# A change to a kernel

A Trainium2 kernel in Tile. Each change is traced through the code before it is run; then its result is given, and at the end why.

## The inputs

From the reference program:

~~~python
D_MODEL = 1024
BATCH = 1
SEQ = 2048
DEPTH = 1
CHUNK = 64
N_META = 16
D_MIX = D_MODEL
HEAD_DIM = 64
LRU_WIDTH = D_MIX // 4
LRU_HEADS = LRU_WIDTH // HEAD_DIM
CONV_A = 4
LRU_C = 8.0
FOX_WIDTH = D_MIX // 2
FOX_HEADS = FOX_WIDTH // HEAD_DIM
Q_BLOCK = 128
RWKV_WIDTH = D_MIX - LRU_WIDTH - FOX_WIDTH
RWKV_HEADS = RWKV_WIDTH // HEAD_DIM
W_RANK = 64
A_RANK = 64
G_RANK = 128
V_RANK = 32
GN_EPS = 64e-5
A_COLS = 2 * LRU_WIDTH
B_COLS = 3 * FOX_WIDTH + FOX_HEADS
C_COLS = 3 * RWKV_WIDTH + W_RANK + A_RANK + G_RANK
D_IN = A_COLS + B_COLS + C_COLS
C_SPLITS = (RWKV_WIDTH, 2 * RWKV_WIDTH, 3 * RWKV_WIDTH, 3 * RWKV_WIDTH + W_RANK, 3 * RWKV_WIDTH + W_RANK + A_RANK)
D_FF = 2816
CONV_F = 3
EPS = 1e-6
kernel_name = "hybrid_lru_fox_rwkv7_stream_block"
~~~

The reference program's inputs, by name, type and shape:

~~~text
x: float32 [1, 2048, 1024]
meta_tokens: float32 [16, 1024]
norm_mix_pre: float32 [1, 1024]
norm_mix_post: float32 [1, 1024]
norm_ffn_pre: float32 [1, 1024]
norm_ffn_post: float32 [1, 1024]
w_in: float32 [1, 1024, 3080]
w_out: float32 [1, 1024, 1024]
lru_conv_w: float32 [1, 4, 256]
lru_conv_b: float32 [1, 256]
lru_gate_a_w: float32 [1, 4, 64, 64]
lru_gate_a_b: float32 [1, 256]
lru_gate_x_w: float32 [1, 4, 64, 64]
lru_gate_x_b: float32 [1, 256]
lru_lambda: float32 [1, 256]
fox_f_bias: float32 [1, 8]
rwkv_mu: float32 [1, 1024]
rwkv_w0: float32 [1, 256]
rwkv_w_up: float32 [1, 64, 256]
rwkv_a0: float32 [1, 256]
rwkv_a_up: float32 [1, 64, 256]
rwkv_g_up: float32 [1, 128, 256]
rwkv_v0: float32 [0, 256]
rwkv_v_down: float32 [0, 256, 32]
rwkv_v_up: float32 [0, 32, 256]
rwkv_k_k: float32 [1, 256]
rwkv_k_a: float32 [1, 256]
rwkv_r_k: float32 [1, 4, 64]
rwkv_ln_w: float32 [1, 256]
rwkv_ln_b: float32 [1, 256]
ffn_up: float32 [1, 1024, 5632]
ffn_conv: float32 [1, 3, 5632]
ffn_down: float32 [1, 2816, 1024]
~~~

## The kernel

This version passes the check below. Parts that the changes do not touch are left out, as marked.

~~~python
from contextlib import ExitStack, nullcontext
import concourse.bass as bass
import concourse.tile as tile
from concourse import mybir
from concourse.masks import make_identity
from concourse._compat import with_exitstack
F32 = mybir.dt.float32
F32R = mybir.dt.float32r
BF16 = mybir.dt.bfloat16
I32 = mybir.dt.int32
AF = mybir.ActivationFunctionType
ALU = mybir.AluOpType
# ... lines 13 to 15 left out
P = 128
D = 1024
KD = D // P
META = 16
SEQ = 2048
# ... lines 21 to 26 left out
NFF = FF // P
class Core:
    def __init__(self, tc, ctx):
        self.tc = tc
        self.nc = tc.nc
        self.ctx = ctx
        self.uid = 0
        nc = self.nc
        self.const = ctx.enter_context(tc.tile_pool(name="const", bufs=1))
        self.ident = self.const.tile([P, P], F32, name="ident")
# ... lines 37 to 43 stand in the diff
        return f"{s}_{self.uid}"
    def evac(self, out, src):
        self.flip ^= 1
        if self.flip:
            self.acted = self.nc.scalar.activation(out, src, AF.Copy)
        else:
            self.nc.vector.tensor_copy(out, src)
    def row_bcast(self, vec, name):
        n = vec.shape[0]
        t = self.const.tile([P, n], F32, name=name)
        self.nc.sync.dma_start(t[:], vec.rearrange("(o n) -> o n", o=1).broadcast_to([P, n]))
        return t
RSQRT_SEED = float(0x5F3759DF)
def rsqrt(nc, y, x, t, each=None):
    stt = nc.vector.scalar_tensor_tensor
    nc.vector.tensor_scalar(y.bitcast(I32), x.bitcast(I32), -0.5, RSQRT_SEED, op0=ALU.mult, op1=ALU.add)
    for i in range(3):
        stt(t, y, -0.5, y, op0=ALU.mult, op1=ALU.mult)
        nc.vector.tensor_tensor(t, t, x, op=ALU.mult)
        if each is not None and i == 2:
# ... lines 64 to 88 left out
def rstd_of(core, v, src, width, junk):
    ss = v[:, 4:5]
    if core.root:
        half = width // 2
        sums = ss, v[:, 5:6]
        for i, acc in enumerate(sums):
            cs = slice(half * i, half * i + half)
            core.nc.scalar.activation(junk[:, cs], src[:, cs], AF.Square, accum_out=acc)
        return rstd_root(core, v, sums, width)
    core.nc.scalar.activation(junk, src, AF.Square, accum_out=ss)
    if core.power is not None:
        ms, y = v[:, 0:1], v[:, 2:3]
        core.nc.vector.tensor_scalar(ms, ss, 1.0 / width, EPS, op0=ALU.mult, op1=ALU.add)
        core.powered = core.nc.gpsimd.tensor_tensor(y, ms, core.power[: ms.shape[0], :], op=ALU.pow)
        return y
    return rstd_from(core.nc, v, ss, width, core.apart)
def norm_transpose(core, pools, psum, src, rows, gain, pieces, after=nullcontext):
# ... lines 106 to 111 stand in the diff
        rs = rstd_of(core, v[:rows], xt[:rows], D, junk[:rows])
    nc.vector.scalar_tensor_tensor(xt[:rows], xt[:rows], rs, gain[:rows], op0=ALU.mult, op1=ALU.mult)
    transpose_split(core, psum, xt, rows, pieces)
def transpose_split(core, psum, xt, rows, pieces):
    nc = core.nc
    for k0 in range(0, KD, 4):
        ps = psum.tile([P, 4, P], F32, tag="mm", name=core.n("pst"))
        for k in range(4):
            nc.tensor.transpose(
                ps[:, k, :rows], xt[:rows, (k0 + k) * P : (k0 + k + 1) * P], core.ident[:rows, :rows]
            )
# ... lines 123 to 130 stand in the diff
    load_parts(core, raws, src, hi[:], lo[:])
    return hi, lo
def load_parts(core, raws, src, hi, lo, behind=()):
    pool, tag, bufs = raws
    raw = pool.tile(list(hi.shape), F32, tag=tag, name=core.n("raw"), bufs=bufs)
    core.loaded = core.nc.sync.dma_start(raw[:], src)
    with ExitStack() as order:
        for ins in behind:
            order.enter_context(core.tc.issue_after(ins.ins))
        core.rounded = core.nc.scalar.activation(hi, raw[:], AF.Copy)
    core.nc.vector.tensor_tensor(lo, raw[:], hi, op=ALU.subtract)
# ... lines 142 to 145 left out
def w_in_tokens(part):
    tiles = [(0, META)] + [(META + P * i, P) for i in range(SEQ // P)]
    cuts = ((0, 4, 7), (7, 10, 13), (13, 15, 17))[part]
    return [tiles[a:e] for a, e in zip(cuts, cuts[1:])]
def w_in_norm(core, pools, psum, x, meta, gain, part):
    blocks = []
    for b, tl in enumerate(w_in_tokens(part)):
        t0 = tl[0][0]
        n = sum(r for _, r in tl)
        hi = pools["xn"].tile([P, KD, n], F32R, tag=f"xh{b}", name=core.n("xh"))
        lo = pools["xn"].tile([P, KD, n], F32R, tag=f"xl{b}", name=core.n("xl"))
        blocks.append((t0, n, tl, hi, lo))
    def tile(block, s, rows):
        t0, _, _, hi, lo = block
        src = meta if s < META else x[s - META : s - META + rows, :]
        late = part == 1 and (s, rows) not in blocks[0][2][:2]
        after = (lambda: core.tc.issue_after(core.rounded.ins)) if late else nullcontext
        norm_transpose(core, pools, psum, src, rows, gain, [(hi, lo, s - t0, 0, rows)], after)
    core.unturned = []
    for block in blocks:
        for s, rows in block[2]:
            if part == 0 and block is blocks[1]:
                core.unturned.append((block, s, rows))
            else:
                tile(block, s, rows)
    core.turn_tile = lambda: tile(*core.unturned.pop(0))
# ... lines 172 to 184 stand in the diff
        core.turns += part == 2
        pl, tags = (pools["nt"], ("nt_x", "nt_x")) if core.turns % 4 > 1 else (pools["w"], ("wh", "wl"))
        pair = [pl.tile([P, KD, P], F32R, tag=tag, name=core.n(s)) for s, tag in zip(("wh", "wl"), tags)]
    for t, kept in zip(pair, w_in_kept(scr, c0)):
        t = t[:].rearrange("p k c -> p (k c)").bitcast(F32)
        core.loaded = core.nc.sync.dma_start(*((kept, t) if part == 0 else (t, kept)))
    return pair
def w_in_step(core, pools, psum, weights, block, kind, c0, scr):
    nc = core.nc
    wh, wl = weights
    st = pools["st"]
    t0, n, tl, hi, lo = block
    ps = psum.tile([P, 512], F32, tag="mm", name=core.n("psp"))
    for k in range(KD):
        mm3(nc, ps[:, :n], wh[:, k], wl[:, k], hi[:, k], lo[:, k], k == 0, k == KD - 1)
    if kind in ("q", "k"):
        sc = 0.125 if kind == "q" else 1.0
        r0 = c0 - (512 if kind == "q" else 1024)
        oh = st.tile([P, 400], F32R, tag="sth", name=core.n("sth"))
        ol = st.tile([P, 400], F32R, tag="stl", name=core.n("stl"))
        core.acted = nc.scalar.activation(oh[:, :n], ps[:, :n], AF.Copy, scale=sc)
        nc.vector.scalar_tensor_tensor(ol[:, :n], ps[:, :n], sc, oh[:, :n], op0=ALU.mult, op1=ALU.subtract)
        nc.sync.dma_start(scr[kind + "h"][r0 : r0 + P, t0 : t0 + n], oh[:, :n].bitcast(F32))
        nc.sync.dma_start(scr[kind + "l"][r0 : r0 + P, t0 : t0 + n], ol[:, :n].bitcast(F32))
# ... lines 209 to 211 left out
    if kind != "v":
        r0 = c0 if kind == "a" else c0 - 2056 + A_ROWS
# ... lines 214 to 218 left out
        for i, (s, rows) in enumerate(tl):
# ... lines 220 to 234 left out
def w_in_gate(core, pools, psum, w_in, blocks, scr, part):
    nc = core.nc
    c0 = 2048
    home, tag = ("w", "wh") if part else ("us", "us")
    w = pools[home].tile([P, KD, P], F32R, tag=tag, name=core.n("fw"))
    flat, kept = w[:].rearrange("p k c -> p (k c)").bitcast(F32), w_in_kept(scr, 3 * D)[0]
    if part == 0:
        raw = pools["st"].tile([P, KD, 8], F32, tag="stv", name=core.n("fraw"))
        nc.sync.dma_start(raw[:], w_in[:, c0 : c0 + 8].rearrange("(k p) c -> p k c", p=P))
        nc.vector.memset(w[:].bitcast(F32), 0.0)
        nc.scalar.activation(w[:, :, 0:8], raw[:], AF.Copy)
        nc.vector.tensor_tensor(w[:, :, 32:40], raw[:], w[:, :, 0:8], op=ALU.subtract)
# ... lines 247 to 249 left out
    def products(t0, n, tl, hi, lo):
        ps = psum.tile([P, 512], F32, tag="mm", name=core.n("psf"))
        for k in range(KD):
            nc.tensor.matmul(ps[:, :n], w[:, k], hi[:, k], start=k == 0, stop=False)
            nc.tensor.matmul(ps[:, :n], w[:, k], lo[:, k], start=False, stop=k == KD - 1)
        a = pools["st"].tile([8, 400], F32, tag="sth", name=core.n("fa"))
        nc.scalar.activation(a[:, :n], ps[32:40, :n], AF.Copy)
# ... lines 257 to 260 left out
def w_in_part(core, pools, psum, w_in, blocks, scr, part):
    gate = w_in_gate(core, pools, psum, w_in, blocks, scr, part)
    units = [("c", 2056 + P * i) for i in range(8)] + [("a", P * i) for i in range(4)]
    units += [(s, c + P * i) for s, c in (("k", 1024), ("v", 1536), ("q", 512)) for i in range(4)]
    waiting = [None]
    def step(*args):
        after = w_in_step(core, pools, psum, *args, scr)
        if waiting[0]:
            waiting[0]()
        waiting[0] = after
# ... lines 271 to 277 stand in the diff
            gate(*block)
            yield i > 0
            for w, kind, c0 in firsts:
                step(w, block, kind, c0)
                if i == 0:
                    core.turn_tile()
                yield i > 0
            while core.unturned:
                core.turn_tile()
        del units[:2]
# ... lines 288 to 292 left out
    for kind, c0 in units[:-2]:
        w = w_in_weights(core, pools, w_in, c0, scr, part)
        for block in blocks:
            step(w, block, kind, c0)
            yield block is blocks[-1]
    last = [(w_in_weights(core, pools, w_in, c0, scr, part), kind, c0) for kind, c0 in units[-2:]]
    for block in blocks:
        for w, kind, c0 in last:
            step(w, block, kind, c0)
            yield kind == "q" and c0 == last[-1][2]
def scratch(tc, ctx, core):
    dr = ctx.enter_context(tc.tile_pool(name="scr", bufs=1, space=DRAM))
    scr = {
# ... lines 306 to 312 left out
        "mix": dr.tile([D, T], F32, name="scr_mix"),
        "h": dr.tile([T, D], F32, name="scr_h"),
        "ff": dr.tile([FF, SEQ], F32, name="scr_ff"),
        "part": dr.tile([SEQ, D], F32, name="scr_part"),
        "us": dr.tile([NFF, P, 4 * 512], F32, name="scr_us"),
        "wo": dr.tile([KD, 2, P, D], F32, name="scr_wo"),
        "wk": dr.tile([3 * D // P + 1, 2, P, D], F32, name="scr_wk"),
# ... lines 320 to 322 left out
        scr[s] = dr.tile([512, T], F32, name="scr_" + s)
# ... lines 324 to 332 left out
    core.future = c.tile([META, META], F32, name="future")
    core.futureb, core.identb = (c.tile([P, P], BF16, name=s) for s in ("futureb", "identb"))
# ... lines 335 to 340 left out
    core.ones_row = c.tile([1, P], F32, name="ones_row")
    nc.vector.memset(core.ones_row[:], 1.0)
    core.ccol = c.tile([P, NKT, NH], F32, name="ccol")
    nc.vector.memset(core.ccol[:], 0.0)
    core.cref = c.tile([P, NKT, NH], F32, name="cref")
    core.ncref = c.tile([1, NKT, NH], F32, name="ncref")
    core.ctail = c.tile([NH, META], F32, name="ctail")
    nc.vector.memset(core.ctail[:], 0.0)
    core.ones_col = c.tile([P, 1], F32R, name="ones_col")
    nc.vector.memset(core.ones_col[:].bitcast(F32), 1.0)
    core.ones_64 = c.tile([META, 64], F32, name="ones_64")
    nc.vector.memset(core.ones_64[:], 1.0)
    core.ones_8 = c.tile([NH, 1], F32, name="ones_8")
    nc.vector.memset(core.ones_8[:], 1.0)
def gate_block(core, R, f_bias, scr, tl):
    nc = core.nc
    t0, n = tl[0][0], sum(r for _, r in tl)
    if t0 == 0:
        core.fb = core.const.tile([NH, 1], F32, name="fb")
        nc.sync.dma_start(core.fb[:], f_bias.rearrange("(h o) -> h o", o=1))
# ... lines 361 to 367 stand in the diff
    nc.scalar.activation(a, a, AF.Ln, bias=1.0)
    nc.vector.tensor_scalar(x, x, core.fb[:], 0.0, op0=ALU.add, op1=ALU.min)
    nc.vector.tensor_tensor(x, x, a, op=ALU.subtract)
    o = META if t0 else 0
    call = R.t([NH, 512], "sq")[:, : o + n]
    c = call[:, o:]
    if o:
        nc.vector.tensor_copy(call[:, :o], core.ctail[:])
    nc.vector.tensor_tensor_scan(
# ... lines 377 to 380 left out
    nc.scalar.activation(ch, c, AF.Copy, scale=-1.0)
    nc.vector.scalar_tensor_tensor(cl, c, -1.0, ch, op0=ALU.mult, op1=ALU.subtract)
# ... lines 383 to 385 left out
    ps = R.pe()
# ... lines 387 to 391 left out
        ps = R.pe()
# ... lines 393 to 395 left out
    ps = R.pe()
# ... lines 397 to 401 left out
    nc.scalar.activation(core.ncref[:, js].rearrange("p j h -> p (j h)"), ps[0:1, :w], AF.Copy, scale=-1.0)
class Attn:
    ONES = 1
    def __init__(self, core, pool, psum, more, scr):
        self.core, self.pool, self.psum, self.more, self.scr = core, pool, psum, more, scr
# ... lines 407 to 431 left out
    def fixed(self, q, k, ones):
        if q is not None:
# ... lines 434 to 436 left out
        if k is not None:
# ... lines 438 to 457 left out
    def keys(self, h, nt):
        nc, scr = self.nc, self.scr
        n = META + P * (nt - 1)
# ... lines 461 to 477 left out
        def values():
            nc.sync.dma_start(v1[:, : nt - 1], scr["v"][: n - META, r].rearrange("(j p) d -> p j d", p=P))
            nc.sync.dma_start(v1[:META, nt - 1], scr["v"][n - META : n, r])
# ... lines 481 to 483 left out
        nc, core, scr = self.nc, self.core, self.scr
        k1, k2, v1 = keys
        r = slice(64 * h, 64 * h + 64)
        t0, n, ref = META + 512 * b, 512, 4 * b
# ... lines 488 to 499 left out
        for i, (qo, rows, prior) in enumerate(qt):
# ... lines 501 to 518 left out
        ps = self.mx()
# ... lines 520 to 532 left out
    def meta(self, pool):
        nc, core, scr = self.nc, self.core, self.scr
# ... lines 535 to 542 left out
        for t, r0, src in ((k2, 0, "kh"), (q3, 0, "qh"), (k1, 0, "kh"), (k1, 64, "kl"), (q1, 0, "qh"), (q1, 64, "qh"), (q2, 0, "ql")):
            nc.sync.dma_start(t[r0 : r0 + 64].bitcast(F32), heads(src))
# ... lines 545 to 550 left out
        ps = eight(self.mx(), META)
# ... lines 552 to 561 left out
        nc.vector.scalar_tensor_tensor(sh[:, 0], sh[:, 0], -1.0, ref, op0=ALU.mult, op1=ALU.subtract)
        tt(sh[:, 1], ref, col, op=ALU.subtract)
        yield
        ps = self.mx()
# ... lines 566 to 568 left out
        ps = eight(self.mx(), META)
# ... lines 570 to 594 left out
    def weights(self, h, b, keys, queries, fill):
        nc, core, scr = self.nc, self.core, self.scr
        k1, k2, v1 = keys
        q1, q2, bias = queries
        t0, n = META + 512 * b, 512
# ... lines 600 to 607 left out
        def group_scores(group):
            nonlocal done
            out = []
            for jj in range(0, len(group), 2):
# ... lines 612 to 615 left out
                for j, rows, c0, mw, mo in group[jj : jj + 2]:
                    w, ks = n - c0, P * j
                    ps = self.ps("sc", 2)
                    nc.tensor.matmul(ps[:rows, :w], k1[:, ks : ks + rows], q1[:, c0:n], start=True, stop=False)
                    self.scored = nc.tensor.matmul(
                        ps[:rows, :w], k2[:, ks : ks + rows], q2[:, c0:n], start=False, stop=True
# ... lines 622 to 631 left out
        def group_values(group, ps_, start, end):
# ... lines 633 to 636 left out
            for i, ((p, _), (j, rows, c0, mw, mo)) in enumerate(zip(ps_, group)):
                at = 64 * (i % 2)
                with core.tc.issue_after(self.scored.ins):
# ... lines 640 to 644 left out
                if i % 2 == 0 and i + 1 < len(group):
                    core.tc.add_manual_dep(
                        mm.ins, ps_[i + 1][1].ins.name,
# ... lines 648 to 663 left out
        def ending(po, acc):
            while len(self.later) > 8:
                self.later.pop(0)[2]()
            o, oh = self.t([64, 512], "o", bufs=4), self.t([64, 512], "oh")
            c1 = kt[1][2]
            nc.scalar.activation(oh[:, c1:n], po[64:128, c1:n], AF.Copy)
            if c1:
                nc.scalar.activation(o[:, :c1], po[0:64, :c1], AF.Copy)
# ... lines 672 to 677 left out
            def single():
                ps = self.mx()
                nc.tensor.matmul(ps[0:1, :n], core.ones_col[:].bitcast(F32), acc[:, :n], start=True, stop=True)
                core.acted = nc.scalar.activation(acc[0:1, :n], ps[0:1, :n], AF.Copy)
                queue.dma_start(scr["den"][h : h + 1, ts], acc[0:1, :n])
                queue.dma_start(dcol[:, :g], scr["den"][h, ts].rearrange("(p c) -> p c", c=g))
            def total():
                ah, al = (self.t([P, 512], "oh", F32R) for _ in range(2))
                core.acted = nc.scalar.activation(ah[:, :n], acc[:, :n], AF.Copy)
                nc.gpsimd.tensor_tensor(al[:, :n], acc[:, :n], ah[:, :n], op=ALU.subtract)
# ... lines 688 to 690 left out
                nc.scalar.activation(acc[0:1, :n], ps[0:1, :n], AF.Copy)
                queue.dma_start(scr["den"][h : h + 1, ts], acc[0:1, :n])
                queue.dma_start(dcol[:, :g], scr["den"][h, ts].rearrange("(p c) -> p c", c=g))
            def invert():
# ... lines 695 to 697 left out
                queue.dma_start(rb[0][:, :n], scr["rden"][h : h + 1, ts].broadcast_to([64, n]))
# ... lines 699 to 702 left out
            for d, f in zip(self.DELAYS, (single if queue is nc.gpsimd else total, invert, scale)):
# ... lines 704 to 716 left out
    def flush(self):
# ... lines 718 to 720 left out
        while self.loads:
            self.loads.pop(0)()
# ... lines 723 to 727 left out
    def tick(self):
        self.clock += 1
        while self.later and self.later[0][0] <= self.clock:
            with self.core.tc.issue_after(self.reduced.ins):
                self.later.pop(0)[2]()
        if self.clock % 2:
            with self.core.tc.issue_after(self.reduced.ins):
                next(self.beside, None)
    AHEAD = 2
    def run(self, pool, third):
        self.queue = self.nc.sync
        ready = []
        for half, bs in enumerate(((0, 1), (2, 3))):
            if half:
                self.rear(third, "k2_2")
                self.beside = self.meta(pool)
            for h in range(NH):
                self.wide = (half, h) >= WIDE
                keys = self.keys(h, 4 * bs[-1] + 5)
                for b in bs:
# ... lines 748 to 751 left out
                    if len(ready) == self.AHEAD:
                        self.weights(*ready.pop(0), fill)
# ... lines 754 to 768 left out
        while len(self.later) > 1:
            self.later.pop(0)[2]()
def columns(core, pool, psum, vecs, name, out=None):
    nc = core.nc
    total = sum(v.shape[0] for v in vecs)
    if out is None:
        out = core.const.tile([P, total], F32, name=name)
    at = 0
    rows = pool.tile([P, P], F32, tag="colrows", name=core.n("rows"))
    todo = list(vecs)
    done = 0
    while todo:
        v = todo.pop(0)
# ... lines 782 to 869 left out
class Rwkv:
# ... lines 871 to 876 left out
        self.core, self.pool, self.dpool, self.psum, self.epsum = core, pool, dpool, psum, epsum
        self.scr, self.k = scr, k
# ... lines 879 to 887 left out
        raw = self.t([P, 2, 260], "raw", bufs=2)[:, :, : c1 - c0]
# ... lines 889 to 892 left out
        raw = self.raw(C0R + row, c0 - 1, c0 + n)
# ... lines 894 to 902 left out
        c0 = PAD + self.start(b)
        nc, k, core = self.nc, self.k, self.core
# ... lines 905 to 921 left out
        for rows, s, out in ((slice(0, 64), "w0_h", sig), (slice(64, 128), "a0_h", av)):
# ... lines 923 to 932 left out
        rows = min(P, n)
        spans = [(q, p) for q in range(n // rows) for p in range(2)]
        ps = self.pe()
# ... lines 936 to 951 left out
        ps = both(self.pe())
# ... lines 953 to 982 left out
        ps = self.pe()[:, : 2 * n]
# ... lines 984 to 987 left out
    def chunks(self, b, nch, sg, rav, bk, wc, bon):
        nc, k, core = self.nc, self.k, self.core
# ... lines 990 to 995 left out
        for c0 in range(0, m2, 4):
# ... lines 997 to 1061 left out
        xt, xr, u1, x1 = (xu[:, i] for i in range(4))
# ... lines 1063 to 1084 left out
        ps = bank(32)
# ... lines 1086 to 1088 left out
        tt(u1, ps, m1.to_broadcast([P, m2, 32]), op=ALU.mult)
        yield
        ps = bank(32)
# ... lines 1092 to 1096 left out
        ps = bank(32)
# ... lines 1098 to 1104 left out
        ps = bank(32)
# ... lines 1106 to 1111 left out
        ps = bank(32)
# ... lines 1113 to 1118 left out
        ps = bank(64)
# ... lines 1120 to 1160 left out
        gain = self.ps().rearrange("p (c a t) -> p c a t", a=2, t=64)
# ... lines 1162 to 1188 left out
        mean, ss, r1, t0 = (sm[:R_, i] for i in range(4))
# ... lines 1190 to 1239 left out
        t0 = self.start(b) + a
# ... lines 1241 to 1286 left out
    t0 = max(0, Rwkv.start(b))
    n = min(T, Rwkv.start(b + 1)) - t0
    c0 = PAD + t0
# ... lines 1290 to 1304 left out
        ps = R.pe()
# ... lines 1306 to 1336 left out
        self.core, self.pools, self.wide, self.turn = core, pools, False, -1
# ... lines 1338 to 1345 left out
def w_out_split(core, pool, w_out, scr):
    for k in range(KD):
        raw = pool.tile([P, D], F32, tag="nt_x", name=core.n("raw"))
        with core.tc.issue_after(core.loaded.ins):
            core.nc.sync.dma_start(raw[:], w_out[k * P : (k + 1) * P, :])
        yield
        hi, lo = (pool.tile([P, D], F32R, tag="nt_x", name=core.n("wo")) for _ in range(2))
        with core.tc.issue_after(core.acted.ins):
            core.nc.scalar.activation(hi[:], raw[:], AF.Copy)
        core.nc.vector.tensor_tensor(lo[:], raw[:], hi[:], op=ALU.subtract)
        with core.tc.issue_after(core.loaded.ins):
            for i, t in enumerate((hi, lo)):
                core.nc.sync.dma_start(scr["wo"][k, i], t[:].bitcast(F32))
        yield
def w_out_load(core, pool, scr):
    nc = core.nc
    wh = pool.tile([P, KD, D], F32R, tag="woh", name="woh", bufs=1)
    wl = pool.tile([P, KD, D], F32R, tag="wol", name="wol", bufs=1)
# ... lines 1364 to 1367 left out
def w_out_tile(core, pool, psum, scr, w, x, meta, gain, s, rows, v, after=(), behind=()):
# ... lines 1369 to 1373 left out
    with ExitStack() as order:
        for ins in after:
            order.enter_context(core.tc.issue_after(ins.ins))
        load_parts(core, (pool, "wr", 1), mixed, mh[:, :, :rows], ml[:, :, :rows], behind)
    xt = pool.tile([P, D], F32, tag="wx", name=core.n("wx"))
    nc.sync.dma_start(xt[:rows], meta[s : s + rows, :] if s < META else x[s - META : s - META + rows, :])
    halves = []
    for c in range(2):
        ps = psum.next()
# ... lines 1383 to 1386 left out
    junk = pool.tile([P, D], BF16, tag="jk", name=core.n("jk"), bufs=1)
    add_normed(core, pool, halves, rows, gain, xt, [junk[:, 512 * c : 512 * c + 512] for c in range(2)])
    nc.sync.dma_start(scr["h"][s : s + rows, :], xt[:rows])
    return rstd_of(core, v[:rows], xt[:rows], D, junk[:rows]) if v is not None else None
def add_normed(core, pool, halves, rows, gain, x, junk):
# ... lines 1392 to 1396 left out
    if core.root:
        r1 = rstd_root(core, v[:rows], (s0, s1), D)
    else:
        nc.vector.tensor_tensor(s0, s0, s1, op=ALU.add)
        r1 = rstd_from(nc, v[:rows], s0, D, core.apart)
    for c in range(2):
        cs = slice(512 * c, 512 * c + 512)
        y = halves[c][:rows]
        nc.vector.scalar_tensor_tensor(y, y, r1, gain[:rows, cs], op0=ALU.mult, op1=ALU.mult)
        core.finished = nc.vector.tensor_tensor(x[:rows, cs], x[:rows, cs], y, op=ALU.add)
def add_scaled(core, pool, halves, gain, x, junk):
# ... lines 1408 to 1412 left out
    for c, y in enumerate(halves):
        nc.vector.tensor_tensor(y, y, gain[:, 512 * c : 512 * c + 512], op=ALU.mult)
    r1 = rstd_root(core, v, sums, D)
# ... lines 1416 to 1423 left out
HK = KD // 2
# ... lines 1425 to 1430 left out
def ffn_fetch(core, pool, scr, s, rows):
    xt = pool.tile([P, D], F32, tag="nt_x", name=core.n("xt"))
    t0 = s + META - HALO
    core.nc.sync.dma_start(xt[:rows], scr["h"][t0 : t0 + rows, :])
    return xt
def ffn_norm(core, psum, xt, s, rows, rs, gain, quarters, sup, after=nullcontext):
    nc = core.nc
    with after():
        nc.vector.scalar_tensor_tensor(xt[:rows], xt[:rows], rs[:rows], gain[:rows], op0=ALU.mult, op1=ALU.mult)
    for half in range(2):
        ps = psum.tile([P, 4, P], F32, tag="mm", name=core.n("pst"))
        for k in range(HK):
            k0 = P * (HK * half + k)
            nc.tensor.transpose(ps[:, k, :rows], xt[:rows, k0 : k0 + P], core.ident[:rows, :rows])
# ... lines 1445 to 1458 left out
def ffn_sums(core, q, after=nullcontext):
    q["t3"] = q["b0"]
    for k in range(HK):
        for o, x, y in (("t1", "b0", "a0"), ("t2", "b1", "t1"), ("t3", "b1", "b0"), ("t4", "a1", "t2")):
            with after():
                core.nc.gpsimd.tensor_tensor(q[o][:, k], q[x][:, k], q[y][:, k], op=ALU.subtract)
            yield
def split(core, hi, lo, src, eng=None):
    core.nc.scalar.activation(hi, src, AF.Copy)
    (eng or core.nc.vector).tensor_tensor(lo, src, hi, op=ALU.subtract)
def ffn_operand(core, pools, q, i):
    core.slot = (getattr(core, "slot", -1) + 1) % len(pools)
# ... lines 1471 to 1474 left out
def up_sums(core, pool, w_up, scr, js):
# ... lines 1476 to 1478 left out
    for j, z in ((j, n * i) for j in js for i in range(2)):
# ... lines 1480 to 1485 left out
        for o, x, y in ((v0, g0, v0), (g0, v1, g0), (g1, g1, g0)):
            tt(o, x, y, op=ALU.subtract)
# ... lines 1488 to 1490 left out
def down_sums(core, raws, w_down, scr, after):
    nc = core.nc
    for k in range(DOWN_PAIRS):
        l0, r0, l1, r1 = q = [raws.tile([P, 512], F32, tag="uq", name=core.n("ds")) for _ in range(4)]
# ... lines 1495 to 1497 left out
        for i, (o, x, y) in enumerate(((l0, r0, l0), (r0, r1, r0), (r1, r1, l0), (l1, l1, r1))):
            with after():
                nc.gpsimd.tensor_tensor(o[:], x[:], y[:], op=ALU.subtract)
# ... lines 1501 to 1503 left out
SUM_OF = {"s1": ("v0", "v1", ALU.add), "s2": ("s1", "g0", ALU.subtract), "s4": ("g1", "s2", ALU.subtract),
          "s3": ("g0", "v0", ALU.subtract)}
class UpWeights:
    def __init__(self, core, raws, ring, w_up, scr, j, sup):
        self.core, self.raws, self.ring, self.w_up, self.scr, self.j = core, raws, ring, w_up, scr, j
        self.own = sup == 0 and j not in EARLY
        self.raw = {s: self.load(s) for s in ("g0", "v0", "v1", "g1")} if self.own else {}
    def new(self):
        return self.raws.tile([P, HK, P], F32, tag="uq", name=self.core.n("uq"))
    def load(self, s):
        raw, j = self.new(), self.j
        if s in SUMS:
            src = self.kept(s)
        else:
            r0, c0 = 512 * int(s[1]), FF * (s[0] == "v") + P * j
            src = self.w_up[r0 : r0 + 512, c0 : c0 + P].rearrange("(k p) c -> p k c", p=P)
        self.core.nc.sync.dma_start(raw[:], src)
# ... lines 1521 to 1524 left out
    def operand(self, i):
        core, s = self.core, OPERANDS[i][0]
# ... lines 1527 to 1535 left out
        self.ring.append(self.ring.pop(0))
# ... lines 1537 to 1552 left out
def ffn_up(core, raws, ring, pool, banks, w_up, cw, scr, between, tokens):
# ... lines 1554 to 1557 left out
    ahead = UpWeights(core, raws, ring, w_up, scr, 0, 0)
# ... lines 1559 to 1563 left out
    def conv(src, u, j, n):
        y = pool.tile([P, FBLK], F32, tag="uy", name=core.n("uy"), bufs=UY)
        cc = u * NFF + j
        core.taken = nc.scalar.activation(y[:, :n], src[:, 2 : n + 2], AF.Copy, scale=cw[:, 88 + cc : 89 + cc])
        for i in (1, 0):
            core.conved = stt(
                y[:, :n], src[:, i : n + i], cw[:, 44 * i + cc : 44 * i + cc + 1], y[:, :n], op0=ALU.mult, op1=ALU.add
# ... lines 1571 to 1575 left out
        core.pooled = nc.gpsimd.tensor_tensor(v[:, :n], g[:, :n], v[:, :n], op=ALU.mult)
        nc.sync.dma_start(scr["ff"][P * j : P * j + P, b0 : b0 + n], v[:, :n])
    for at, (sup, j) in enumerate(units):
# ... lines 1579 to 1583 left out
        if more:
            ahead = UpWeights(core, raws, ring, w_up, scr, *units[at + 1][::-1])
        ws_next, bank = [], {}
        turn ^= 1
        for i, (name, (_, _, at_)) in enumerate(PRODUCTS.items()):
# ... lines 1589 to 1595 left out
            behind = nullcontext()
            if name in ("p1", "p5", "p6"):
                t = s({"p1": "ga", "p5": "vb", "p6": "u2"}[name])
                copied = nc.scalar.activation(t, ps, AF.Copy)
                ga, vb, u2 = (t, None, None) if name == "p1" else (ga, t, None) if name == "p5" else (ga, vb, t)
                if at == 0:
                    behind = core.tc.issue_after(copied.ins)
            with behind:
# ... lines 1604 to 1625 left out
            else:
                src = ps
                if not more:
                    src = s("ga")
                    nc.scalar.activation(src, ps, AF.Copy)
                va = conv(src, 1, j, n[0])
# ... lines 1632 to 1642 left out
def down_operands(core, raw, slot, w_down, scr, k, some=range(len(DOWN_PRODUCTS))):
    out, of = [], list(DOWN_PRODUCTS.values())
    for i in some:
        s, t = of[i][1], raw()
        if s in DOWN_SUMS:
            a = 512 * DOWN_SUMS.index(s)
            src = scr["ds"][k, :, a : a + 512]
        else:
            r0, c0 = P * (2 * k + int(s[1])), 512 * (s[0] == "r")
            src = w_down[r0 : r0 + P, c0 : c0 + 512]
        core.nc.sync.dma_start(t, src)
# ... lines 1654 to 1657 left out
class Down:
    def __init__(self, core, spool, fpool, rpool, epool, psum, scr, gain, out):
        self.core, self.spool, self.fpool, self.rpool, self.epool, self.psum = core, spool, fpool, rpool, epool, psum
        self.scr, self.gain, self.out = scr, gain, out
    def side(self, k, pair):
        core, nc = self.core, self.core.nc
        u = self.fpool.tile([P, 8, P], F32, tag="u", name=core.n("u"))
        src = self.scr["ff"][2 * P * k : 2 * P * (k + 1), 2 * P * pair : 2 * P * (pair + 1)]
        self.loaded = nc.sync.dma_start(
            u[:, 0:4].rearrange("p (j i) t -> p j (i t)", j=2), src.rearrange("(j p) t -> p j t", p=P)
# ... lines 1668 to 1675 left out
        tt(s2, s1, a0, op=ALU.subtract)
        tt(s3, a0, b0, op=ALU.subtract)
        tt(s4, a1, s2, op=ALU.subtract)
# ... lines 1679 to 1683 left out
    def pair(self, pair, ks, weights, ahead, rest=None, stored=False, following=None):
        core, nc = self.core, self.core.nc
        tt = nc.vector.tensor_tensor
        ps = {s: self.bank() for s in DOWN_PRODUCTS}
        if rest:
            ps["rb"] = self.bank()
        def products(k, side, some):
            for (name, (s, _)), wk in list(zip(DOWN_PRODUCTS.items(), weights(k)))[some]:
                last = k == ks[-1] and not (rest and name in ("p2", "p3", "p4"))
                mm3(nc, ps[name][:], *side[s], wk[:, 0], wk[:, 1], k == ks[0], last, stored)
        kept = []
        for i, k in enumerate(ks):
# ... lines 1696 to 1700 left out
            while kept and not (rest and following is None and k == ks[-2]):
                products(*kept.pop(0))
            if stored and i == DOWN_STORED:
                for name, half in zip(("p4", "rb", "p2", "p3"), self.parts):
                    if name == "rb":
                        nc.scalar.activation(ps[name][:], half[:], AF.Copy)
                    else:
                        tt(ps[name][:], ps[name][:], half[:], op=ALU.add)
            if following is not None and k == ks[-DOWN_FETCH]:
                with core.tc.issue_after(self.loaded.ins):
# ... lines 1711 to 1721 left out
        nc.scalar.activation(la, ps["p1"][:], AF.Copy)
        nc.scalar.activation(rb, ps["p5"][:], AF.Copy)
        nc.scalar.activation(lb, ps["p7"][:], AF.Copy)
# ... lines 1725 to 1733 left out
    def fetch(self, pair):
        out = []
        for i, c in ((0, 0), (0, 512), (1, 0), (1, 512)):
            t0 = P * (2 * pair + i)
            t = self.rpool.tile([P, 512], F32, tag="dq", name=self.core.n("pt"))
            self.core.nc.sync.dma_start(t[:], self.scr["part"][t0 : t0 + P, c : c + 512])
            out.append(t)
        return out
    def rows(self, pair):
        out = []
        for i in range(2):
            t0 = META + P * (2 * pair + i)
            t = self.spool.tile([P, D], F32, tag="hx", name=self.core.n("hx"))
# ... lines 1747 to 1749 left out
    def first(self, pair, ks, weights, ahead):
        nc = self.core.nc
        for i, halves in zip((1, 0), self.pair(pair, ks, weights, ahead)):
            t0 = P * (2 * pair + i)
            for c, y in enumerate(halves):
                nc.sync.dma_start(self.scr["part"][t0 : t0 + P, 512 * c : 512 * c + 512], y)
    def second(self, pair, ks, weights, ahead, rest, stored, following):
        core, nc = self.core, self.core.nc
        a, b, junk = self.pair(pair, ks, weights, ahead, rest, stored, following)
        with core.tc.issue_after(self.loaded.ins):
            hx = self.rows(pair)
        for i, halves in ((0, b), (1, a)):
            t0 = P * (2 * pair + i)
            for c, done in enumerate(add_scaled(core, self.spool, halves, self.gain, hx[i], junk)):
                if following is None:
                    nc.sync.dma_start(self.out[t0 : t0 + P, 512 * c : 512 * c + 512], done)
            if following is not None:
# ... lines 1767 to 1773 left out
class Beside:
# ... lines 1775 to 1778 left out
    def step(self):
        while self.gens:
# ... lines 1781 to 1783 left out
            except StopIteration:
                self.gens.pop(0)
# ... lines 1786 to 1795 left out
def recurrences(core, R, lk, f_bias, scr, blocks, part):
# ... lines 1797 to 1799 left out
    for b in ((0, 1, 2), (3, 4, 5), (6, 7, 8))[part]:
# ... lines 1801 to 1806 left out
_INS = [
    "x", "meta_tokens", "norm_mix_pre", "norm_mix_post", "norm_ffn_pre", "norm_ffn_post", "w_in", "w_out",
# ... lines 1809 to 1812 left out
_OUTS = [((1, SEQ, D), "float32")]
@with_exitstack
def hybrid_block_kernel(ctx: ExitStack, tc: tile.TileContext, args, out):
    a = {s: v[0] if s != "meta_tokens" else v for s, v in args.items()}
    nc = tc.nc
    core = Core(tc, ctx)
    scr = scratch(tc, ctx, core)
    x, meta = a["x"], a["meta_tokens"]
# ... lines 1821 to 1825 left out
    def pool(es, name, bufs, **kw):
        return es.enter_context(tc.tile_pool(name=name, bufs=bufs, **kw))
    right = {"side": "right"}
    early = {"reuse_waits": "tile"}
    def spread(pl, vec, name):
        t = pl.tile([P, D], F32, tag=name, name=name)
        nc.sync.dma_start(t[:], vec.rearrange("(o n) -> o n", o=1).broadcast_to([P, D]))
        return t
    rsv = base.tile([P, 6 * len(FFN_TILES)], F32, name="rsv")
    cw = base.tile([P, 3 * 2 * NFF], F32, name="ffn_cols")
    with ExitStack() as p1:
        core.const = pool(p1, "const1", 1)
        dp = pool(p1, "dp", 2, space=DRAM)
        rec = ExitStack()
        ps_rw = pool(rec, "ps_rw", 2, space=PSUM, **right)
        ps_ae = pool(rec, "ps_ae", 1, space=PSUM, **right)
        rc = pool(rec, "rc", 1, **right)
        gp = pool(rec, "gp", 1, **right)
# ... lines 1844 to 1850 stand in the diff
            split_out = w_out_split(core, pools["nt"], a["w_out"], scr)
            core.power = core.const.tile([P, 1], F32, name="power")
            nc.vector.memset(core.power[:], -0.5)
            following = w_in_norm(core, pools, ps_mm, x, meta, g_pre, 0)
            for part in range(3):
                blocks = following
                units = w_in_part(core, pools, ps_mm, a["w_in"], blocks, scr, part)
                for i in range(READY if part == 0 else 0):
# ... lines 1859 to 1865 stand in the diff
                    for r in range(0, A_ROWS + C_ROWS, P):
                        with tc.issue_after(core.powered.ins):
                            nc.gpsimd.dma_start(scr["p"][r : r + P, 0:PAD], zeros[:])
                    with tc.issue_after(core.powered.ins):
# ... lines 1870 to 1876 stand in the diff
                        {
                            s[5:]: (v.rearrange("h d -> (h d)") if s == "rwkv_r_k" else v)
                            for s, v in a.items() if s.startswith("rwkv_")
                        },
                    )
                    lk = lru_consts(
                        core, gp, ps_ae,
                        {
                            "conv_w": a["lru_conv_w"], "conv_b": a["lru_conv_b"], "ga_w": a["lru_gate_a_w"],
# ... lines 1886 to 1891 left out
                    p1c.close()
                    R = Rwkv(core, rp, dp, ps_rw, ps_ae, scr, rk)
                    beside = Beside(PACE)
                i = READY + 1 if part == 0 else 1
                for whole in units:
                    if whole and i == READY + 1:
                        beside.add(recurrences(core, R, lk, a["fox_f_bias"], scr, blocks, part))
# ... lines 1899 to 1901 left out
                    if part == 1 and i > 1:
                        next(split_out, None)
                    if part and i % 2 == 0:
                        with tc.issue_after(core.loaded.ins):
                            next(sums, None)
                    i += 1
                run(sums) if part == 2 else None
                if part < 2:
                    following = w_in_norm(core, pools, ps_mm, x, meta, g_pre, part + 1)
                else:
                    core.power = None
# ... lines 1913 to 1926 left out
    with ExitStack() as p3:
# ... lines 1928 to 1931 left out
        g_fpre = spread(gf, a["norm_ffn_pre"], "g_fpre")
# ... lines 1933 to 1939 left out
        with p2:
            ps_wo.append(pool(p2, "ps_wo2", 1, space=PSUM, **right))
            banks = Banks(core, [(ps_f[0], "up", 3), (ps_wo[0], "wo", 2), (ps_wo[1], "wo", 1)])
            g_post = spread(pool(p2, "gpost", 1, **right), a["norm_mix_post"], "g_post")
# ... lines 1944 to 1948 left out
            for i, (f, rows) in enumerate(FFN_TILES):
                with tc.issue_after(at.steps[-2].ins) if i in HELD else nullcontext():
                    rs[i] = w_out_tile(
                        core, wp, banks, scr, w, x, meta, g_post, f + META - HALO, rows,
# ... lines 1953 to 1958 left out
                if i == LATE:
                    with tc.issue_after(core.finished.ins):
                        at.later.pop()[2]()
                for _ in range(NORMS if i > LATE else 0):
                    if todo:
                        q, f, rows = todo.pop(0)
                        xt = ffn_fetch(core, np_, scr, f, rows)
                        ffn_norm(core, ps_n, xt, f, rows, rs[q], g_fpre, quarters[0], 0)
# ... lines 1967 to 1973 left out
        def fetch():
            if todo:
                q, f, rows = todo.pop(0)
                fetched.append((q, f, rows, ffn_fetch(core, np_, scr, f, rows)))
        def slot():
            down.append(down.pop(0))
            home = down[-1]
            return home.tile([P, 2, 512], F32R, tag="dw", name=core.n("dw")) if hasattr(home, "tile") else home
        def between(sup, j):
# ... lines 1983 to 1999 left out
            elif fetched:
                q, f, rows, xt = fetched.pop(0)
                fetch()
                behind = lambda: tc.issue_after(core.conved.ins)
                if rs[q] is None:
# ... lines 2005 to 2007 left out
                    for half, acc in enumerate(sums_):
                        with tc.issue_after(core.taken.ins):
                            nc.scalar.activation(
                                junk[:rows], xt[:rows, 512 * half : 512 * half + 512], AF.Square, accum_out=acc
                            )
                    with behind():
                        rs[q] = rstd_root(core, v, sums_, D)
                ffn_norm(core, ps_n, xt, f, rows, rs[q], g_fpre, quarters[sup], sup, behind)
                if not fetched:
                    sums.append(ffn_sums(core, quarters[sup], lambda: tc.issue_after(core.pooled.ins)))
# ... lines 2018 to 2020 left out
        later = down_sums(core, tmp, a["ffn_down"], scr, lambda: tc.issue_after(core.pooled.ins))
# ... lines 2022 to 2025 left out
    with ExitStack() as p4:
# ... lines 2027 to 2030 left out
        g_fpost = dpe.tile([P, D], F32, tag="gain", name="g_fpost")
# ... lines 2032 to 2039 left out
        ended = core.taken.ins, core.conved.ins
        def weights(k):
            have = ws.setdefault(k, [])
            if len(have) < len(DOWN_PRODUCTS):
                raw = lambda: dwr.tile([P, 512], F32, tag="dq", name=core.n("raw"))[:]
                with ExitStack() as behind:
                    for ins in ended if k in range(*DOWN_HELD) else ():
                        behind.enter_context(tc.issue_after(ins))
# ... lines 2048 to 2051 left out
        for i in range(2):
            rest.append(dwn.tile([P, 2, D], F32R, tag=f"r{i}", name=core.n("dwn")))
        for pair in range(pairs - 1):
            def ahead(i):
                if pair == DOWN_REST and i == DOWN_AHEAD:
                    for i, t in enumerate(rest):
                        at = P * (2 * DOWN_PAIRS + i)
                        with tc.issue_after(steps.loaded.ins):
                            load_parts(core, (dpo, "hx", None), a["ffn_down"][at : at + P, :], t[:, 0], t[:, 1])
            steps.first(pair, range(DOWN_CUT), weights, ahead)
            if pair == 1:
                gain = a["norm_ffn_post"].rearrange("(o n) -> o n", o=1).broadcast_to([P, D])
                nc.sync.dma_start(g_fpost[:], gain)
        def ahead(i):
            k = DOWN_CUT + i - DOWN_AHEAD
            if k in range(DOWN_CUT, DOWN_PAIRS):
                with tc.issue_after(steps.loaded.ins):
# ... lines 2069 to 2073 left out
def kernel(**inputs):
# ... lines 2075 to 2081 left out
    for name in _INS:
        a = _np.ascontiguousarray(inputs[name])
        arrays[f"in_{name}_dram"] = a
        args[name] = nc.dram_tensor(
            f"in_{name}_dram", a.shape, _mybir.dt.from_np(a.dtype), kind="ExternalInput"
        ).ap()
    shape, dtype = _OUTS[0]
    out = nc.dram_tensor("out_0_dram", shape, _mybir.dt.from_np(_np.dtype(dtype)), kind="ExternalOutput").ap()
# ... lines 2090 to 2093 left out
~~~

## The check

Each version is built for the chip and then run in the instruction-level simulator with its race detector on. The run must end, and the outputs must be finite and agree with the reference within bounds. A version can fail by a data race, a semaphore race, a deadlock, NaN or inf, wrong values, a read of memory that it has not written, or a refusal by the build. The simulator fills memory that was never written with NaN and refuses most reads of bytes that still belong to an earlier tile. Tile gives a tile its slot at its first write; tiles of one tag take their slots in the order in which the code first writes them, while other ready work may be reordered; a deadlock over slots is found when the kernel is built.

## Change 1, to the kernel above

~~~diff
--- before.py
+++ after.py
@@ -37,7 +37,7 @@
         make_identity(nc, self.ident[:])
         self.flip = 0
         self.root = self.apart = False
-        self.power = None
+        self.power = self.gain = None
         self.turns = 0
     def n(self, s):
         self.uid += 1
@@ -106,6 +106,9 @@
     nc = core.nc
     xt = pools["nt"].tile([P, D], F32, tag="nt_x", name=core.n("xt"))
     nc.sync.dma_start(xt[:rows], src)
+    if core.gain is not None and rows == P:
+        core.gain()
+        core.gain = None
     junk = pools["st"].tile([P, D], BF16, tag="stv", name=core.n("xj"))
     v = pools["nt"].tile([P, 6], F32, tag="rs", name=core.n("rs"))
     with after():
@@ -123,8 +126,8 @@
         ks = slice(k0, k0 + 4)
         for hi, lo, c, r0, n in pieces:
             ds_, ss_ = slice(c, c + n), slice(r0, r0 + n)
-            nc.scalar.activation(hi[:, ks, ds_], ps[:, :, ss_], AF.Copy)
-            nc.vector.tensor_tensor(lo[:, ks, ds_], ps[:, :, ss_], hi[:, ks, ds_], op=ALU.subtract)
+            core.high = nc.scalar.activation(hi[:, ks, ds_], ps[:, :, ss_], AF.Copy)
+            core.low = nc.vector.tensor_tensor(lo[:, ks, ds_], ps[:, :, ss_], hi[:, ks, ds_], op=ALU.subtract)
 def split_load(core, pool, raws, src, shape, tag):
     hi = pool.tile(shape, F32R, tag=tag + "h", name=core.n(tag + "h"))
     lo = pool.tile(shape, F32R, tag=tag + "l", name=core.n(tag + "l"))
@@ -172,13 +175,15 @@
     return blocks
 def w_in_kept(scr, c0):
     return scr["wk"][c0 // P]
-def w_in_weights(core, pools, w_in, c0, scr, part, raw=None):
+def w_in_weights(core, pools, w_in, c0, scr, part, raw=None, behind=False):
     src = w_in[:, c0 : c0 + P].rearrange("(k p) c -> p k c", p=P)
     if raw is not None:
         pair = hi, lo = [pools["w"].tile([P, KD, P], F32R, tag=s, name=core.n(s)) for s in ("wh", "wl")]
         core.loaded = core.nc.sync.dma_start(raw, src)
-        core.rounded = core.nc.scalar.activation(hi[:], raw, AF.Copy)
-        core.nc.vector.tensor_tensor(lo[:], raw, hi[:], op=ALU.subtract)
+        with core.tc.issue_after(core.high.ins) if behind else nullcontext():
+            core.rounded = core.nc.scalar.activation(hi[:], raw, AF.Copy)
+        with core.tc.issue_after(core.low.ins) if behind else nullcontext():
+            core.nc.vector.tensor_tensor(lo[:], raw, hi[:], op=ALU.subtract)
     elif part == 0:
         pair = split_load(core, pools["w"], (pools["nt"], "nt_x", None), src, [P, KD, P], "w")
     else:
@@ -271,7 +276,7 @@
     if part == 0:
         raws = pools["rp"].tile([P, 2, KD, P], F32, tag="rw_e", name=core.n("raw"))
         firsts = [
-            (w_in_weights(core, pools, w_in, c0, scr, part, raws[:, i]), kind, c0)
+            (w_in_weights(core, pools, w_in, c0, scr, part, raws[:, i], i > 0), kind, c0)
             for i, (kind, c0) in enumerate(units[:2])
         ]
         for i, block in enumerate(blocks):
@@ -361,7 +366,8 @@
     def new(s, dt=F32):
         return R.t([NH, 400], s, dt)[:, :n]
     x = new("k")
-    nc.sync.dma_start(x, scr["f"][:, t0 : t0 + n])
+    with core.tc.issue_after(core.begun):
+        nc.sync.dma_start(x, scr["f"][:, t0 : t0 + n])
     a = new("r")
     nc.scalar.activation(a, x, AF.Abs, bias=core.fb[:])
     nc.scalar.activation(a, a, AF.Exp, scale=-1.0)
@@ -1844,7 +1850,9 @@
         rp = pool(rec, "rp", 1, **right)
         with ExitStack() as p1a:
             ps_mm = pool(p1a, "ps_mm", 5, space=PSUM)
-            g_pre = spread(pool(p1a, "gpre", 1), a["norm_mix_pre"], "g_pre")
+            g_pre = pool(p1a, "gpre", 1).tile([P, D], F32, tag="g_pre", name="g_pre")
+            gain = a["norm_mix_pre"].rearrange("(o n) -> o n", o=1).broadcast_to([P, D])
+            core.gain = lambda: nc.sync.dma_start(g_pre[:], gain)
             pools = {"xn": pool(p1a, "xn", 1), "nt": pool(p1a, "nt", 4), "w": pool(p1a, "w", 2), "st": pool(p1a, "st", 2)}
             pools["us"], pools["rp"] = pool(p1a, "us", 1), rp
             sums = up_sums(core, pools["us"], a["ffn_up"], scr, EARLY)
@@ -1859,7 +1867,7 @@
                     while not next(units):
                         pass
                     if i == 4:
-                        begun = core.loaded.ins
+                        core.begun = core.loaded.ins
                 if part == 0:
                     zeros = pools["st"].tile([P, PAD], F32, tag="sth", name="zeros")
                     nc.vector.memset(zeros[:], 0.0)
@@ -1870,7 +1878,7 @@
                         attn_consts(core)
                     shared, core.const = core.const, rc
                     p1c = ExitStack()
-                    p1c.enter_context(tc.issue_after(begun))
+                    p1c.enter_context(tc.issue_after(core.begun))
                     p1c.enter_context(tc.issue_after(core.powered.ins))
                     rk = rwkv_consts(
                         core, gp, ps_ae,
~~~

### Trace

1. The diff, hunk by hunk.
 - `Core.__init__`: `core.gain` starts as None.
 - `norm_transpose`: after the load of `xt`, a stored callback runs if `core.gain is not None and rows == P`, then is cleared.
 - `transpose_split`: the two operand splits get names, `core.high` (ScalarE) and `core.low` (VectorE). No operand changes.
 - `w_in_weights`: a new `behind` puts the rounding behind `core.high` and the subtraction behind `core.low`. Tags `wh` and `wl` are unchanged.
 - `w_in_part`: `i > 0` is passed, so the second weight pair is the one held.
 - `gate_block`: the load of `x` from `scr["f"]` is placed behind `core.begun`.
 - Kernel body: `g_pre` becomes a bare [128, 1024] F32 tile in pool "gpre", whose DMA is the callback `core.gain`; `begun` becomes `core.begun` in two places.

2. Space. Formerly `spread(pool(p1a, "gpre", 1), ...)` made `t = pl.tile([P, D], F32, tag=name, name=name)` with the name "g_pre". The new line makes the same shape, dtype and tag in a pool of the same name and bufs. Growth is 0 bytes, and no new PSUM tile appears.

3. Names for ordering: `core.high` and `core.low`. Are they set before they are read? `following = w_in_norm(core, pools, ps_mm, x, meta, g_pre, 0)` is traced before the loop makes `w_in_part(..., 0)`. Block 0 of part 0 calls `tile` for each of its tiles, and each reaches `transpose_split`, which sets both names. The only read with `behind` true is at i = 1 of `firsts`, after that. Both names exist, and this closes.

4. Could these edges form a cycle? At i = 1, `raws[:, 1]` is loaded by `core.loaded = core.nc.sync.dma_start(raw, src)` outside the two blocks. The ScalarE rounding goes behind the ScalarE split of the last tile turned so far, and the VectorE subtraction behind the VectorE split of that tile. Both targets were traced earlier. They need `ps`, `xt` and `hi`, none of which comes from this weight pair. Block 1's tiles are only appended to `core.unturned`, so neither name points at a later tile. No cycle comes from these edges.

5. `core.begun`. It is assigned at `if i == 4:` in the loop `for i in range(READY if part == 0 else 0)`. READY is not printed, but the old code read local `begun` at the same place after the same loop, so the old read already required that trip. The new reader is `gate_block`; the call line itself is left out. Its generators are built by `recurrences(...)` and added only at `if whole and i == READY + 1`, after the constants block that reads `core.begun` itself. The added edge puts one sync-queue DMA behind an earlier traced sync-queue DMA. The data dependency on `scr["f"]` remains Tile's to track. This closes on the printed lines.

6. The gain callback, the moved write. Who writes `g_pre` before its first read? The body now runs `g_pre = pool(p1a, "gpre", 1).tile(...)`, then `core.gain = lambda: nc.sync.dma_start(g_pre[:], gain)`. Making the lambda issues nothing. The next lines make pools, `sums`, `split_out` and `core.power`, and memset `core.power`; none calls `core.gain()`. Then comes `w_in_norm(..., g_pre, 0)`.

7. The first trip by hand. In `w_in_tokens(0)`, `tiles = [(0, META)] + [(META + P * i, P) ...]`, which is (0, 16), (16, 128), (144, 128), (272, 128), and so on. The cuts for part 0 are (0, 4, 7), so block 0 is tiles 0 to 3 and block 1 is tiles 4 to 6. Block 0 has n = 16 + 3 * 128 = 400, which agrees with the [P, 400] staging tiles.

 The loop `for block in blocks: for s, rows in block[2]` starts with s = 0, rows = 16. The condition `part == 0 and block is blocks[1]` is false for block 0, so `tile(block, 0, 16)` runs at once. It takes `src = meta`, and `late` is false. It calls `norm_transpose` with rows = 16.

8. Inside that call `xt[:16]` is loaded. The test `core.gain is not None and rows == P` is True and 16 == 128, so it is False. The callback does not run. Then `rs = rstd_of(...)` and `nc.vector.scalar_tensor_tensor(xt[:rows], xt[:rows], rs, gain[:rows], op0=ALU.mult, op1=ALU.mult)` read `gain[:16]`, which is `g_pre[:16]`, 1024 floats in each of 16 partitions.

 The second trip has s = 16, rows = 128. There `core.gain()` issues the DMA that writes all of `g_pre`, and `core.gain` becomes None. Later trips, such as s = 272, and all of parts 1 and 2 see a written gain. So the sole write is traced one tile after the first read.

9. Can scheduling rescue the first read? Tile tracks dependencies in traced order: the read in trip 1 comes first, so the DMA in trip 2 is a write after that read and must wait for it. The reordering freedom covers ready work only, so it cannot turn the later DMA into the source of the earlier read. A tile also gets its slot at its first write, and here the read precedes any write; `g_pre` has no bytes of its own at that point.

 Might an unseen line write the tile? From the creation of `g_pre` to the call, and through `w_in_norm` and `norm_transpose` up to the multiply, every line is printed or in the diff. `rstd_of`, also printed along the path taken, receives no gain. No writer exists.

10. How does it show? The bytes read are either never written, which the simulator fills with NaN, or belong to no placed tile. If the read were let through, `xt[:16]` would become NaN, pass through the transposes into `xh0` and `xl0`, and poison the 16 meta tokens' projections. The refusal of the unwritten read comes before any NaN in an output. It is not a data race, since the later DMA would be ordered after the read.

11. Weighing. The ordering edges of steps 3 to 5 close. The fault of steps 7 to 9 is certain on every schedule and lies in the first norm tile of the kernel: the guard `rows == P` skips the 16-row meta tile, which is the first reader of `g_pre`. The forecast is a failure by a read of memory never written. A builder complaint about a tile read without a slot, or NaN downstream, are the less likely forms of the same fault.

Verdict before the run: it reads memory that it has not written, or goes out of bounds (chance of passing: 3 in 100).

### Result

The version read memory that it had not written, or went out of bounds.

~~~text
RuntimeError: Attempt to read data for sbuf tensor g_pre_112 (id: 9) accessed memory that's uninitialized
~~~

## Trying a fix

Steps 7 to 9 of the trace found this fault. The message's `g_pre_112` is the SBUF tile `g_pre`, which the 16-row meta tile's multiply reads before any write. The repair has to trace the gain load before that multiply, still behind the first token load.

~~~diff
--- before.py
+++ after.py
@@ -107,5 +107,5 @@
     xt = pools["nt"].tile([P, D], F32, tag="nt_x", name=core.n("xt"))
     nc.sync.dma_start(xt[:rows], src)
-    if core.gain is not None and rows == P:
+    if core.gain is not None:
         core.gain()
         core.gain = None
~~~

The first call of `norm_transpose` now loads the 16 meta rows, then runs the callback, so `g_pre` is written in full before its first multiply and Tile makes every reader wait for it. The callback is then cleared, so one DMA results. No bytes or tiles are added. The remaining risk is a second fault in the unexecuted ordering edges, above all `gate_block` behind `core.begun`, whose caller is left out. The named targets are all traced earlier, so this weighs little. Chance of passing: 91 in 100.

The patched version passed the check.

The run confirms that the patched version passes with the write of `g_pre` traced before its first multiply; it was not run on a chip. The patch cures the fault. It gives up one part of the change's order: the gain load now stands behind the 16-row load only, not behind the first 128-row load too. Calling `core.gain()` just before the multiply would be another place. The ordering edges passed only together with the rest.

## Why change 1 failed

The rule that decides the case comes from the code and the message: most reads, this VectorE multiply's among them, must follow a traced write of the same bytes, and a write traced later is ordered after that read and cannot supply it. Before the change, `spread` made the tile and issued its load in one call, ahead of `w_in_norm`, so no condition stood between the tile and its write.

A chip would be harmed too: the multiply would scale the 16 meta rows by whatever SBUF held, since the code has no earlier write of the tile. Not run on a chip.

The trace in hindsight. The forecast was right, and steps 7 and 8 decided it. The patched version bears them out: with the `rows == P` part of the test gone and nothing else altered, the check passes. One sentence of step 9 goes too far: it says that `g_pre` has no bytes of its own at the read, but the message reports a read of a named sbuf tensor, so the tile had been placed and only its contents were missing. The verdict does not rest on that sentence. Step 10 left open whether the bytes were unwritten or belonged to no placed tile, and step 11 kept a builder complaint as a lesser form; the message settles both, since the program was built and the simulator reported uninitialized memory. Step 5 rested partly on left-out lines, READY and the call of `gate_block`; the verdict did not need them, and the patched version passed with the edges of steps 3 to 5 in place.

To carry over. When a load is moved into a callback run under a condition inside a loop, evaluate that condition on the first trip with the real sizes, and check that no reader of the loaded tile is traced on a trip where the condition is still false.
